# A change to a kernel

A Trainium2 kernel in Tile. Each change is traced through the code before it is run; then its result is given, and at the end why.

## The inputs

From the reference program:

~~~python
D_MODEL = 1024
BATCH = 1
SEQ = 256
DEPTH = 2
EPS = 1e-6
HEAD_DIM = 64
ATTN_Q_HEADS = 8
ATTN_KV_HEADS = 2
ATTN_GROUP = ATTN_Q_HEADS // ATTN_KV_HEADS
ATTN_WIDTH = ATTN_Q_HEADS * HEAD_DIM
KV_WIDTH = ATTN_KV_HEADS * HEAD_DIM
WINDOW = 128
ATTN_BLOCK = WINDOW
ROPE_THETA = 10000.0
SSM_HEADS = 8
SSM_HEAD_DIM = 64
SSM_WIDTH = SSM_HEADS * SSM_HEAD_DIM
SSM_GROUPS = 2
SSM_HEADS_PER_GROUP = SSM_HEADS // SSM_GROUPS
SSM_STATE = 128
CONV_WIDTH = 4
CONV_CH = SSM_WIDTH + 2 * SSM_GROUPS * SSM_STATE
CHUNK = 128
MIX_WIDTH = ATTN_WIDTH + SSM_WIDTH
IN_WIDTH = ATTN_WIDTH + 2 * KV_WIDTH + SSM_WIDTH + CONV_CH + SSM_HEADS
IN_SPLITS = [ATTN_WIDTH,
             ATTN_WIDTH + KV_WIDTH,
             ATTN_WIDTH + 2 * KV_WIDTH,
             ATTN_WIDTH + 2 * KV_WIDTH + SSM_WIDTH,
             ATTN_WIDTH + 2 * KV_WIDTH + SSM_WIDTH + CONV_CH]
FFN_DIM = 2816
N_EXPERTS = 8
TOP_K = 2
EXPERT_DIM = 3584
MOE_BLOCK = 256
N_DENSE = (DEPTH + 1) // 2
~~~

The reference program's inputs, by name, type and shape:

~~~text
x: float32 [1, 256, 1024]
c: float32 [1, 1024]
positions: int32 [1, 256]
ada_w: float32 [2, 1024, 6144]
ada_b: float32 [2, 6144]
norm_mix_g: float32 [2, 1024]
norm_ffn_g: float32 [2, 1024]
w_in: float32 [2, 1024, 2312]
w_out: float32 [2, 1024, 1024]
attn_sinks: float32 [2, 8]
conv_w: float32 [2, 4, 1024]
conv_b: float32 [2, 1024]
dt_bias: float32 [2, 8]
a_log: float32 [2, 8]
d_skip: float32 [2, 8]
ssm_norm_g: float32 [2, 512]
ffn_w_gate: float32 [1, 1024, 2816]
ffn_w_up: float32 [1, 1024, 2816]
ffn_w_down: float32 [1, 2816, 1024]
router_w: float32 [1, 1024, 8]
moe_w_gate: float32 [1, 8, 1024, 3584]
moe_w_up: float32 [1, 8, 1024, 3584]
moe_w_down: float32 [1, 8, 3584, 1024]
final_norm_g: float32 [1024]
~~~

## The kernel

This version passes the check below. Parts that the changes do not touch are left out, as marked.

~~~python
import numpy as np
from contextlib import ExitStack
import concourse.bass as bass
import concourse.tile as tile
from concourse import mybir
F32 = mybir.dt.float32
F32R = mybir.dt.float32r
I32 = mybir.dt.int32
U32 = mybir.dt.uint32
AF = mybir.ActivationFunctionType
OP = mybir.AluOpType
AX = mybir.AxisListType
P = 128
D = 1024
KT = D // P
T = 256
DEPTH = 2
EPS = 1e-6
IN_W = 2312
FFN = 2816
NE = 8
ED = 3584
CAP = P
NEG = -1.0e30
RAW = 2080
RAW_BUFS = 8
SPLIT_BUFS = 5
LOOK = 3
DT_Y = 2
DEC_Y = 1
LATE_I = 1
SM_LIMIT = 38
LIMIT = 168
HP_LIMIT = 50
LATE_LIMIT = 300
TWO_PI = [6.28125, 0.0019340515136718750, 1.25590001e-06, 1.15e-12]
def two_pi_parts():
    left = 2.0 * np.pi
    parts = []
    for bits in (9, 11, 11):
        e = np.floor(np.log2(left))
        q = 2.0 ** (e - bits + 1)
        v = np.floor(left / q) * q
        parts.append(float(v))
        left -= v
    parts.append(float(np.float32(left)))
    return parts
class Weight:
    def __init__(self, parts, nk, width):
        self.parts, self.half, self.width = parts, nk // 2, width
    def _at(self, which, k):
        t = self.parts[k // self.half][which]
        o = (k % self.half) * self.width
        return t[:, o:o + self.width]
    def hi(self, k, a=0, b=None):
        return self._at(0, k)[:, a:b]
    def lo(self, k, a=0, b=None):
        return self._at(1, k)[:, a:b]
class Stream:
# ... lines 60 to 73 left out
    def pump(self):
        while self.loaded < len(self.units):
            j = self.loaded
            if self.held < RAW_BUFS:
                self.held += 1
                self.load(j, [self.raw_pool.tile([P, RAW], F32, name="raw")])
# ... lines 80 to 107 left out
    def lend(self, limit, parts):
        self.spare.append((limit, parts))
        self.pump()
    def view(self, j, a, b):
        base = 0
        for t in self.tiles[j]:
            w = t.shape[-1]
            lo, hi = max(a, base), min(b, base + w)
            if lo < hi:
                yield lo - a, t[:, lo - base:hi - base]
            base += w
    def _split(self):
# ... lines 120 to 130 left out
        hi = self.split_pool.tile([P, RAW // 2], F32R, name="hi")
        lo = self.split_pool.tile([P, RAW // 2], F32R, name="lo")
        for o, t in self.view(j, a, a + h):
            w = t.shape[-1]
            nc.scalar.activation(hi[:, o:o + w], t, AF.Copy)
            nc.vector.tensor_tensor(lo[:, o:o + w], t, hi[:, o:o + w].bitcast(F32), op=OP.subtract)
        self.parts[j].append((hi, lo))
        self.split_half += 1
        self.split_count += 1
        if self.split_half == 2:
            self.split_unit, self.split_to = None, j + 1
            self.release(j)
        return True
    def prime(self, n=LOOK):
        while self.split_count < self.used_count + n and self._split():
            pass
    def take_cols(self, tag):
        parts = self.take(tag, 2).parts
        return [[[parts[n][i][:, k * 512:(k + 1) * 512] for i in range(2)] for k in range(2)] for n in range(2)]
    def take(self, tag, nk):
        j = self.next
        u = self.units[j]
        assert u["kind"] == "w" and u["tag"] == tag, (u["tag"], tag)
        self.next += 1
        while j not in self.parts or len(self.parts[j]) < 2:
            assert self._split()
        return Weight(self.parts.pop(j), nk, u["n"] // nk)
    def used(self):
        self.used_count += 1
        self.prime()
    def take_raw(self, tag):
        j = self.next
        u = self.units[j]
        assert u["kind"] == "raw" and u["tag"] == tag, (u["tag"], tag)
        self.next += 1
        return j, self.tiles[j][0]
    def release(self, j):
        if j in self.borrowed:
            self.spare.append(self.borrowed.pop(j))
        else:
            self.held -= 1
        self.pump()
def trunk(ctx, tc, x, c, positions, ada_w, ada_b, norm_mix_g, norm_ffn_g, w_in, w_out, attn_sinks,
# ... lines 174 to 176 left out
    V, A, G, PE = nc.vector, nc.scalar, nc.gpsimd, nc.tensor
    const = ctx.enter_context(tc.tile_pool(name="const", bufs=1))
    raw_pool = ctx.enter_context(tc.tile_pool(name="raws", bufs=RAW_BUFS))
    split_pool = ctx.enter_context(tc.tile_pool(name="splits", bufs=SPLIT_BUFS))
    act = ctx.enter_context(tc.tile_pool(name="act", bufs=1))
    psum = ctx.enter_context(tc.tile_pool(name="psum", bufs=1, space=bass.MemoryType.PSUM))
    def ps(tag):
        return psum.tile([P, 512], F32, name="ps_" + tag, tag=tag, bufs={"w": 3, "m": 3, "d": 1, "a": 1}[tag])
    def bcast_rows(src, n, off=0):
        return bass.AP(tensor=src.tensor, offset=src.offset + off, ap=[[0, P], [1, n]])
    units = []
    def add_w(tag, loads, n):
        units.append(dict(kind="w", tag=tag, loads=loads, n=n))
    def add_cols(tag, w2d, c0, width):
        for kh in range(2):
            src = w2d[kh * 512:(kh + 1) * 512, c0:c0 + width].rearrange("(k p) f -> p k f", p=P)
            add_w(tag, [(0, 4 * width, src)], 4 * width)
    def add_rows(tag, w2d, r0, nrow):
        src = w2d[r0:r0 + nrow * P, :].rearrange("(k p) f -> p k f", p=P)
        add_w(tag, [(0, nrow * D, src)], nrow * D)
    def add_ada(l, g, k):
        units.append(dict(kind="raw", tag=("ada", l, g, k), n=2048,
                          loads=[(0, 2048, ada_w[l, k * P:(k + 1) * P, g * 2048:(g + 1) * 2048])]))
    WIN = [("bc", 1792, 520), ("x", 1280, 512), ("q", 0, 512), ("kv", 512, 256), ("z0", 768, 256), ("z1", 1024, 256)]
    FIRST = (0, 2, 1, 3, 4, 5, 6, 7, 8)
    FIRST_FILL = {0: (0,), 1: (1, 2, 3)}
    def win_units(l):
        out_ = []
        for tag, c0, width in WIN:
            if width == 256:
                src = w_in[l, :, c0:c0 + width].rearrange("(k p) f -> p k f", p=P)
                out_.append(lambda s=src, t=tag: add_w((t, l), [(0, 8 * 256, s)], 8 * 256))
            else:
                for kh in range(2):
                    src = w_in[l, kh * 512:(kh + 1) * 512, c0:c0 + width].rearrange("(k p) f -> p k f", p=P)
                    out_.append(lambda s=src, t=tag, w=width: add_w((t, l), [(0, 4 * w, s)], 4 * w))
        return out_
    FCH = [(i * 512, min(512, FFN - i * 512)) for i in range((FFN + 511) // 512)]
    def ffn_units():
        out_ = []
        for ci, (c0, w) in enumerate(FCH):
            for half in range(0, w, 256):
                for wt, tag in ((ffn_w_gate[0], "g"), (ffn_w_up[0], "u")):
                    src = wt[:, c0 + half:c0 + half + 256].rearrange("(k p) f -> p k f", p=P)
                    out_.append(lambda s=src, t=tag: add_w((t, "ffn"), [(0, 2048, s)], 2048))
                src = ffn_w_down[0, c0 + half:c0 + half + 256, :].rearrange("(k p) f -> p k f", p=P)
                out_.append(lambda s=src: add_w(("d", "ffn"), [(0, 2048, s)], 2048))
        return out_
    def add_ada_half(l, part, k2):
        src = ada_w[l, k2 * 2 * P:(k2 + 1) * 2 * P, 4096 + part * D:4096 + (part + 1) * D].rearrange("(k p) f -> p k f", p=P)
        units.append(dict(kind="raw", tag=("adah", l, part, k2), n=2048, loads=[(0, 2048, src)]))
    WO_ORDER = (2, 3, 0, 1)
    def wo_units(l):
        for kp in WO_ORDER:
            add_rows(("wo", l), w_out[l], kp * 256, 2)
    def add_first(half, k2):
        rows = ada_w[0, k2 * 2 * P:(k2 + 1) * 2 * P, :]
        units.append(dict(kind="raw", tag=("first", half, k2), n=2048, loads=[
            (i * D, (i + 1) * D, rows[:, i * D + half * 512:i * D + half * 512 + 512].rearrange("(k p) f -> p k f", p=P))
            for i in range(2)]))
    for k2 in range(4):
        add_first(0, k2)
    FILL = (0, 0, 1, 2, 1, 2, 1, 3, 2)
    n = 0
    win0 = win_units(0)
    for i, j in enumerate(FIRST):
        win0[j]()
        for k2 in FIRST_FILL.get(i, ()):
            add_first(1, k2)
        for _ in range(FILL[i]):
            if n < KT:
                add_ada(0, 1, n)
            else:
                add_ada_half(0, 0, n - KT)
            n += 1
    assert n == KT + 4
    wo_units(0)
    for k2 in range(4):
        add_ada_half(0, 1, k2)
    n_ffn = 3 * FFN // 256
    n_late = 3 * KT
    ada_at = [(i + 1) * n_late // n_ffn - i * n_late // n_ffn for i in range(n_ffn)]
    n = 0
    for i, f in enumerate(ffn_units()):
        f()
        for _ in range(ada_at[i]):
            add_ada(1, n // KT, n % KT)
            n += 1
    for f in win_units(1):
        f()
    wo_units(1)
    def add_down(e, ch):
        for hf in range(2):
            r0 = ch * 512 + hf * 256
            if (e, ch, hf) == (NE - 1, 6, 1):
                src = moe_w_down[0, e, r0:r0 + 256, :].rearrange("(k p) f -> p k f", p=P)
                add_w(("d", e), [(n * D, (n + 1) * D, src[:, :, n * 512:(n + 1) * 512]) for n in range(2)], 2048)
            else:
                add_rows(("d", e), moe_w_down[0, e], r0, 2)
    first_moe = len(units)
# ... lines 277 to 285 left out
    S = Stream(nc, raw_pool, split_pool, units)
    jp = const.tile([P, P], F32)
    G.iota(jp, pattern=[[1, P]], base=0, channel_multiplier=-1, allow_small_or_imprecise_dtypes=True)
    iota_t = const.tile([P, T], F32)
    G.iota(iota_t, pattern=[[1, T]], base=1, channel_multiplier=0, allow_small_or_imprecise_dtypes=True)
    ident = const.tile([P, P], F32)
    V.tensor_scalar(ident, jp, 0.0, None, op0=OP.is_equal)
    tri = const.tile([P, P], F32)
    V.tensor_scalar(tri, jp, 0.0, None, op0=OP.is_ge)
    before = const.tile([P, P], F32)
    V.tensor_scalar(before, jp, 0.0, None, op0=OP.is_gt)
    BF = mybir.dt.bfloat16
    amask2 = const.tile([P, 2, T], BF)
    amask4 = const.tile([P, 4, P], BF)
    dmask4 = const.tile([P, 4, P], BF)
    identb = const.tile([P, P], BF)
# ... lines 302 to 304 left out
    for i in range(4):
        V.tensor_scalar(amask4[:, i, :], jp, 0.0, NEG, op0=OP.is_gt, op1=OP.mult)
        V.tensor_scalar(dmask4[:, i, :], jp, 0.0, NEG, op0=OP.is_lt, op1=OP.mult)
    V.tensor_copy(identb, ident)
    ones = const.tile([P, P], F32)
    V.memset(ones, 1.0)
    sel4 = const.tile([P, 1], F32)
    V.memset(sel4, 1.0 / 32.0)
    iota8 = const.tile([P, NE], F32)
    G.iota(iota8, pattern=[[1, NE]], base=0, channel_multiplier=0, allow_small_or_imprecise_dtypes=True)
    tok1 = const.tile([P, 2], F32)
    G.iota(tok1, pattern=[[P, 2]], base=1, channel_multiplier=1, allow_small_or_imprecise_dtypes=True)
    crow = act.tile([P, D], F32, name="crow", tag="misc")[0:8, 0:P]
    nc.scalar.dma_start(crow, bass.AP(tensor=c.tensor, offset=c.offset, ap=[[P, 8], [1, P]]))
    xtok = act.tile([P, 2, D], F32, name="xtok", tag="A8")
    for b in range(2):
        nc.sync.dma_start(xtok[:, b, :], x[0, b * P:(b + 1) * P, :])
    rows1 = act.tile([P, P], F32, name="rows1", tag="sq", bufs=3)
    rows2 = act.tile([P, P], F32, name="rows2", tag="sq", bufs=3)
# ... lines 324 to 326 left out
    ct = const.tile([P, KT], F32)
    p = ps("w")
    PE.transpose(p[:, 0:8], crow, ident[0:8, 0:8])
    V.tensor_scalar(ct, p[:, 0:8], 0.5, None, op0=OP.mult)
    cth = act.tile([P, KT], F32, name="cth", tag="amp", bufs=2)
    A.activation(cth, ct, AF.Tanh)
    V.scalar_tensor_tensor(ct, cth, 1.0, ct, op0=OP.add, op1=OP.mult)
    total = act.tile([P, 2], F32, name="total", tag="ftot")
    for b in range(2):
        junk = act.tile([P, D], F32, name="junk", tag="adar")
        started = A.activation(junk, xtok[:, b, :], AF.Square, accum_out=total[:, b:b + 1])
    with tc.issue_after(started.ins):
# ... lines 339 to 345 left out
        small = const.tile([P, 4, DEPTH * 8], F32)
# ... lines 347 to 349 left out
        pos_i = const.tile([P, 2], I32)
        nc.scalar.dma_start(pos_i, bass.AP(tensor=positions.tensor, offset=positions.offset, ap=[[1, P], [P, 2]]))
        ifr = const.tile([P, 32], F32)
        nc.scalar.dma_start(ifr, bcast_rows(inv_freq, 32))
        rw = const.tile([P, KT, NE], F32)
        nc.scalar.dma_start(rw, router_w[0].rearrange("(k p) e -> p k e", p=P))
    xT = const.tile([P, KT, T], F32)
    for b in range(2):
        for h in range(2):
            p = ps("w")
            for k in range(4):
                PE.transpose(p[:, k * P:(k + 1) * P], xtok[:, b, (4 * h + k) * P:(4 * h + k + 1) * P], ident)
            V.tensor_copy(xT[:, 4 * h:4 * h + 4, b * P:(b + 1) * P], p.rearrange("p (k t) -> p k t", k=4))
    vt = const.tile([P, P], F32)
    adab = const.tile([P, 96], F32)
    aneg = const.tile([P, DEPTH * 8], F32)
    def early_vectors():
        p = ps("w")
        PE.transpose(p[:, 0:112], rows2[0:112, :], ident[0:112, 0:112])
        V.tensor_copy(adab, p[:, 0:96])
        V.tensor_copy(vt[:, 112:128], p[:, 96:112])
    def late_vectors():
        p = ps("m")
        PE.transpose(p[:, 0:104], rows1[0:104, :], ident[0:104, 0:104])
        V.tensor_copy(vt[:, 0:104], p[:, 0:104])
        half = vt[:, col["ng"]:col["cw"] + 64]
        V.tensor_scalar(half, half, 0.5, None, op0=OP.mult)
        A.activation(aneg, alog_bc, AF.Exp)
        V.tensor_scalar(aneg, aneg, -1.0, None, op0=OP.mult)
    cs2 = const.tile([P, 2, 2, 64], F32)
    def angles():
        posf = const.tile([P, 2], F32)
        V.tensor_copy(posf, pos_i)
        tp = two_pi_parts()
        tmp = act.tile([P, 8, 2, 32], F32, name="tmp", tag="rm", bufs=2)
# ... lines 385 to 387 left out
        for w_ in range(2):
            kk = tmp[:, 1 + w_]
            quarter = 0.25 if w_ == 0 else 0.0
            MAGIC = 12582912.0
            V.tensor_scalar(kk, ang, 1.0 / (2.0 * np.pi), quarter, op0=OP.mult, op1=OP.add)
            V.tensor_scalar(kk, kk, MAGIC, -MAGIC, op0=OP.add, op1=OP.add)
            r = tmp[:, 3 + w_]
            V.scalar_tensor_tensor(r, kk, -tp[0], ang, op0=OP.mult, op1=OP.add)
            for part in tp[1:]:
                V.scalar_tensor_tensor(r, kk, -part, r, op0=OP.mult, op1=OP.add)
            lim = 3.1415925
            V.tensor_scalar(r, r, quarter * 2.0 * np.pi, lim, op0=OP.add, op1=OP.min)
            V.tensor_scalar(r, r, -lim, None, op0=OP.max)
            if w_ == 0:
                A.activation(cs2[:, 0, :, 0:32], r, AF.Sin)
                V.tensor_copy(cs2[:, 0, :, 32:64], cs2[:, 0, :, 0:32])
            else:
                A.activation(cs2[:, 1, :, 32:64], r, AF.Sin)
                V.tensor_scalar(cs2[:, 1, :, 0:32], cs2[:, 1, :, 32:64], -1.0, None, op0=OP.mult)
    modT = [const.tile([P, 48], F32, name=f"modT{l}") for l in range(DEPTH)]
    ada_ps = {}
    def ada_step(l, g, k):
        j, t = S.take_raw(("ada", l, g, k))
        if k == 0:
            ada_ps[0] = ps("a")
        p = ada_ps[0]
        for i in range(4):
            PE.matmul(p[32 * i:32 * i + 32, :], ct[:, k:k + 1].to_broadcast([P, 32]), t[:, i * 512:(i + 1) * 512],
                      start=(k == 0), stop=(k == KT - 1))
        S.release(j)
        if k == KT - 1:
            ada_out(l, g, p)
    def first_step(half, k2):
        j, t = S.take_raw(("first", half, k2))
        if k2 == 0:
            ada_ps[0] = ps("a")
        p = ada_ps[0]
        for k in range(2):
            for i in range(2):
                q = k * 2 + i
                PE.matmul(p[32 * q:32 * q + 32, :], ct[:, k2 * 2 + k:k2 * 2 + k + 1].to_broadcast([P, 32]),
                          t[:, i * D + k * 512:i * D + (k + 1) * 512], start=(k2 == 0), stop=(k2 == 3))
        S.release(j)
        if k2 == 3:
            ada_ps[1] = act.tile([P, D], F32, name="adar", tag="adar")[:, 0:512]
            A.activation(ada_ps[1], p, AF.Copy)
    def first_out(half):
        r = ada_ps[1]
        p2 = ps("a")
        for i in range(4):
            PE.transpose(p2[:, i * P:(i + 1) * P], r[:, i * P:(i + 1) * P], ident)
        pv = p2.rearrange("p (j c) -> p c j", j=4)[:, 0:P:32, :]
        dst = modT[0][:, 0:16].rearrange("p (c h j) -> p h c j", c=2, h=2)[:, half]
        bias = adab[:, 0:16].rearrange("p (c h j) -> p h c j", c=2, h=2)[:, half]
        V.tensor_tensor(dst, pv[:, 0:2, :], bias, op=OP.add)
        V.tensor_tensor(dst, pv[:, 2:4, :], dst, op=OP.add)
    ada_acc = {}
    def ada_late(l, g, k):
        j, t = S.take_raw(("ada", l, g, k))
        if k == 0:
            ada_acc[g] = act.tile([P, 2048], F32, name="adacc", tag=("A8", "B8", "xbc")[g])
            V.tensor_scalar(ada_acc[g], t[:, 0:2048], ct[:, 0:1], None, op0=OP.mult)
        else:
            V.scalar_tensor_tensor(ada_acc[g], t[:, 0:2048], ct[:, k:k + 1], ada_acc[g], op0=OP.mult, op1=OP.add)
        S.release(j)
        if k == KT - 1:
            p = ps("a")
            for i in range(4):
                PE.matmul(p[32 * i:32 * i + 32, :], ones[:, 0:32], ada_acc[g][:, i * 512:(i + 1) * 512], start=True, stop=True)
            ada_out(l, g, p)
    def ada_out(l, g, p):
        r = act.tile([P, D], F32, name="adar", tag="adar")[:, 0:512]
        A.activation(r, p, AF.Copy)
        p2 = ps("a")
        for i in range(4):
            PE.transpose(p2[:, i * P:(i + 1) * P], r[:, i * P:(i + 1) * P], ident)
        pv = p2.rearrange("p (j c) -> p c j", j=4)[:, 0:P:32, :]
        V.tensor_tensor(modT[l][:, g * 16:(g + 1) * 16].rearrange("p (c j) -> p c j", c=4), pv,
                        adab[:, l * 48 + g * 16:l * 48 + (g + 1) * 16].rearrange("p (c j) -> p c j", c=4), op=OP.add)
    def ada_half(l, part, k2):
        j, t = S.take_raw(("adah", l, part, k2))
        if k2 == 0:
            ada_ps[0] = ps("a")
        p = ada_ps[0]
        for k in range(2):
            kk = k2 * 2 + k
            for i in range(2):
                q = k * 2 + i
                PE.matmul(p[32 * q:32 * q + 32, :], ct[:, kk:kk + 1].to_broadcast([P, 32]),
                          t[:, k * D + i * 512:k * D + (i + 1) * 512], start=(k2 == 0), stop=(k2 == 3))
        S.release(j)
        if k2 == 3:
            r = act.tile([P, D], F32, name="adar", tag="adar")[:, 0:512]
            A.activation(r, p, AF.Copy)
            p2 = ps("a")
            for i in range(4):
                PE.transpose(p2[:, i * P:(i + 1) * P], r[:, i * P:(i + 1) * P], ident)
            pv = p2.rearrange("p (j c) -> p c j", j=4)[:, 0:P:32, :]
            o0 = 32 + part * 8
            dst = modT[l][:, o0:o0 + 8].rearrange("p (c j) -> p c j", c=2)
            V.tensor_tensor(dst, pv[:, 0:2, :], adab[:, l * 48 + o0:l * 48 + o0 + 8].rearrange("p (c j) -> p c j", c=2), op=OP.add)
            V.tensor_tensor(dst, pv[:, 2:4, :], dst, op=OP.add)
    def mod(l, i):
        return modT[l][:, i * 8:(i + 1) * 8]
    def rsqrt(ss, scale, n, tag):
        v = act.tile([P, 2 * n], F32, name="rs_v", tag="rs_v")
        vh = v[:, n:2 * n]
        ti = act.tile([P, n], I32, name="rs_i", tag="rs_i")
        y = act.tile([P, n], I32, name="rs_y" + tag, tag="rs_y" + tag)
        t = act.tile([P, n], F32, name="rs_t", tag="rs_t")
# ... lines 498 to 508 left out
    class Norm:
        def __init__(self, total=None):
            self.p, self.total = None, total
        def add(self, k):
            if self.p is None:
                self.p = ps("m")
            sq = act.tile([P, T], F32, name="sq", tag="sq", bufs=3)
            A.activation(sq, xT[:, k, :], AF.Square)
            i = k % 4
            PE.matmul(self.p[32 * i:32 * i + 32, 0:T], ones[:, 0:32], sq, start=(k < 4), stop=(k >= 4))
        def rstd(self):
            if self.total is not None:
                return rsqrt(self.total, 1.0 / D, 2, "n")
            part = act.tile([P, T], F32, name="npart", tag="sq", bufs=3)
            A.activation(part, self.p[:, 0:T], AF.Copy)
            p2 = ps("m")
            for b in range(2):
                PE.matmul(p2[:, b:b + 1], part[:, b * P:(b + 1) * P], sel4, start=True, stop=True)
            return rsqrt(p2[:, 0:2], 1.0 / D, 2, "n")
        def rstd_bc(self):
            y = self.rstd()
            p3 = ps("m")
            for b in range(2):
                PE.matmul(p3[:, b * P:(b + 1) * P], y[:, b:b + 1].to_broadcast([P, P]), ident, start=True, stop=True)
            return p3[:, 0:T]
    def make_amp(l, which, ks=slice(0, KT)):
        amp = act.tile([P, KT], F32, name="amp", tag="amp", bufs=2)
        g = vt[:, col["nmg" if which == 0 else "nfg"] + l * 8:][:, 0:8]
        V.scalar_tensor_tensor(amp[:, ks], mod(l, 3 * which + 1)[:, ks], 1.0, g[:, ks], op0=OP.add, op1=OP.mult)
        return amp
    def modulate(norm, l, which, amp):
        h = (act.tile([P, KT, T], F32R, name="act_hi", tag="act_hi"), act.tile([P, KT, T], F32R, name="act_lo", tag="act_lo"))
        modulate_part(norm.rstd_bc(), l, which, amp, h, range(KT))
        return h
    def modulate_part(r, l, which, amp, h, ks):
        hi, lo = h
        sh = mod(l, 3 * which)
        for k in ks:
            t = act.tile([P, T], F32, name="nt", tag="sq", bufs=3)
            V.scalar_tensor_tensor(t, xT[:, k, :], amp[:, k:k + 1], r, op0=OP.mult, op1=OP.mult)
            A.activation(hi[:, k, :], t, AF.Identity, bias=sh[:, k:k + 1])
            V.scalar_tensor_tensor(lo[:, k, :], t, sh[:, k:k + 1], hi[:, k, :].bitcast(F32), op0=OP.add, op1=OP.subtract)
    def mm3(o_, s_hi, s_lo, m_hi, m_lo, start, stop):
        PE.matmul(o_, s_hi, m_hi, start=start, stop=False, skip_group_check=True)
        PE.matmul(o_, s_hi, m_lo, start=False, stop=False, skip_group_check=True)
        PE.matmul(o_, s_lo, m_hi, start=False, stop=stop, skip_group_check=True)
    chains = []
    def spawn(gen):
        chains.append([gen, 0])
    def tick(n=1):
        for _ in range(n):
            for ch in list(chains):
                if ch[1] > 0:
                    ch[1] -= 1
                    continue
                try:
                    w_ = next(ch[0])
                    ch[1] = (w_ or 1) - 1
                except StopIteration:
                    chains.remove(ch)
    def drain():
        while chains:
            tick()
    filler = []
    def fill():
        if filler:
            for f in filler.pop(0):
                f()
# ... lines 577 to 601 left out
    def feat_tile(l, h, tag):
        banks = [ps("w"), ps("w")] + [ps("m")] * (tag == "bc")
        for kh in range(2):
            feat_half(l, h, tag, banks, kh)
        return banks
# ... lines 607 to 624 left out
    def hv(t):
        return t.rearrange("p (h d) -> p h d", h=8)
    def per_head(t):
        return t[:, :, None].to_broadcast([P, 8, 64])
    def mixer(l, h, second=None, third=None):
        xbc = act.tile([P, 8, T], F32, name="xbc", tag="xbc")
        zy = act.tile([P, 2, 2, 512], F32, name="zy", tag="B8")
        zs, yv = zy[:, 0], zy[:, 1]
        xx = act.tile([P, 2, 2, 512], F32, name="xx", tag="A8")
        xs, xd = xx[:, 0], xx[:, 1]
        mix = xs.rearrange("p b (a t) -> p (b a) t", t=T)
        misc = act.tile([P, 4, T], F32, name="misc", tag="misc")
        cx = act.tile([P, 2, 512], F32, name="cx", tag="cx")
        qr = act.tile([P, 2, 512], F32, name="qr", tag="qr")
        vtok = misc[:, 0].rearrange("p (b t) -> p b t", b=2)
        kr = act.tile([P, 2, P], F32, name="kr", tag="kr")
        qT = xbc[:, 0:4, :]
        hcols = slice(l * 8, (l + 1) * 8)
        dv = act.tile([P, 6, 16], F32, name="dv", tag="dv")
        dta = act.tile([P, 16], F32, name="dta", tag="dta")
        acs = act.tile([P, 16], F32, name="acs", tag="acs")
        nacs = act.tile([P, 16], F32, name="nacs", tag="nacs")
        eac = act.tile([P, 16], F32, name="eac", tag="eac")
# ... lines 648 to 651 left out
        gs = act.tile([P, 2, 2], F32, name="gs", tag="gs")
        hp = act.tile([P, 512], F32, name="hp", tag="hp")
        dt = dv[:, 5, :]
        def rope(src, nh, b, dst):
            n = nh * 64
            m1 = act.tile([P, 512], F32, name="rm1", tag="rm", bufs=2)
            m2 = act.tile([P, 512], F32, name="rm2", tag="rm", bufs=2)
# ... lines 659 to 673 left out
        def k_chain(bs):
            for b in range(2):
                rope(bs[b][:, 0:P], 2, b, kr[:, b, :])
                A.activation(vtok[:, b, :], bs[b][:, P:2 * P], AF.Copy)
            yield 1
            p = ps("m")
            for b in range(2):
                PE.transpose(p[:, b * P:(b + 1) * P], kr[:, b, :], ident)
            yield 1
            late["kT"] = misc[:, 1]
            A.activation(late["kT"], p[:, 0:T], AF.Copy)
            ready.add("k")
        def attn_unit(n, g, hf):
# ... lines 687 to 689 left out
            sm = act.tile([P, 512], F32, name="sm", tag="sm", bufs=4)
# ... lines 691 to 700 left out
            st = act.tile([P, 4, 4], F32, name="st", tag="st", bufs=3)
# ... lines 702 to 725 left out
            pt = act.tile([P, nb, nh, P], F32, name="pt", tag="pt", bufs=2)
# ... lines 727 to 758 left out
        def mix_chain(g):
            yield from wait_for("win", *(("attn",) + u for u in units_a if u[1] == g))
            mhi, mlo = mixed
            i = 2 * g
            A.activation(mhi[:, i:i + 2, :], mix[:, i:i + 2, :], AF.Copy)
            V.tensor_tensor(mlo[:, i:i + 2, :], mix[:, i:i + 2, :], mhi[:, i:i + 2, :].bitcast(F32), op=OP.subtract)
            ready.add(("mix", g))
        def conv(b0, b1, base):
# ... lines 767 to 776 left out
            for i in range(base, base + 4, 2):
                th = act.tile([P, 512], F32, name="th", tag="rm", bufs=2)
# ... lines 779 to 784 left out
        def wait_for(*keys):
            while not all(k in ready for k in keys):
                yield 1
# ... lines 788 to 843 left out
        def decay(ch, g):
# ... lines 845 to 851 left out
            mt = act.tile([P, 4, P], F32, name="mt", tag="mt" if ch == 0 else "sm", bufs=2 if ch == 0 else 4)
# ... lines 853 to 864 left out
        def x_chain(b0, b1):
# ... lines 866 to 887 left out
            for ch in range(2):
# ... lines 889 to 901 left out
                if ch == 1:
                    t_ = act.tile([P, 512], F32, name="yo", tag="rm", bufs=2)
# ... lines 904 to 966 left out
        mhi = act.tile([P, KT, T], F32R, name="mx_hi", tag="act_hi")
        mlo = act.tile([P, KT, T], F32R, name="mx_lo", tag="act_lo")
# ... lines 969 to 971 left out
    def out_proj(l, m, norm, route=None):
        mhi, mlo, ready = m
        banks = [ps("w"), ps("w"), ps("w"), ps("d")]
        for n, kp in enumerate(WO_ORDER):
            while (("mix", kp) if kp < 2 else ("ssm", kp - 2)) not in ready:
                tick()
            if l == 1 and n == 0:
                assert {"y", "k", "qt"} <= ready
                S.lend(first_moe + LIMIT, lambda: [act.tile([P, D], F32, name="slot", tag=t) for t in ("cx", "qr")])
            w = S.take(("wo", l), 2)
            if n == 3 and route:
                route.prepare()
                S.lend(first_moe + LATE_LIMIT, lambda: [act.tile([P, D], F32, name="slot", tag=t) for t in ("misc", "adar")])
            for k in range(2):
                kk_ = 2 * kp + k
                last = n == 3 and k == 1
                for m_ in range(8):
                    b = banks[m_ // 2][:, (m_ % 2) * T:(m_ % 2 + 1) * T]
                    mm3(b, w.hi(k, m_ * P, (m_ + 1) * P), w.lo(k, m_ * P, (m_ + 1) * P), mhi[:, kk_, :], mlo[:, kk_, :],
                        n == 0 and k == 0 and m_ % 2 == 0, last)
                    if last:
                        V.scalar_tensor_tensor(xT[:, m_, :], b, mod(l, 2)[:, m_:m_ + 1], xT[:, m_, :], op0=OP.mult, op1=OP.add)
                        norm.add(m_)
                        if route:
                            route.add(m_)
                    if m_ == 3:
                        tick()
                S.used()
                tick()
        assert not chains
    def ffn(h, fill):
        hi, lo = h
        fill = list(fill)
        dn = [ps("w"), ps("w"), ps("w"), ps("d")]
        nh = FFN // 256
        count = [0]
        def filler():
            count[0] += 1
            for _ in range(ada_at[count[0] - 1]):
                fill.pop(0)()
        def proj(tag, i):
            b = ps("m")
            w = S.take((tag, "ffn"), 8)
            for hf in range(2):
                for m_ in range(2):
                    for k in range(4 * hf, 4 * hf + 4):
                        mm3(b[:, m_ * T:(m_ + 1) * T], w.hi(k, m_ * P, (m_ + 1) * P), w.lo(k, m_ * P, (m_ + 1) * P),
                            hi[:, k, :], lo[:, k, :], k == 0 and m_ == 0, k == KT - 1)
                S.used()
            filler()
            return b
        def down(i, hh, hl):
            w = S.take(("d", "ffn"), 2)
            for k in range(2):
                for m_ in range(8):
                    mm3(dn[m_ // 2][:, (m_ % 2) * T:(m_ % 2 + 1) * T], w.hi(k, m_ * P, (m_ + 1) * P),
                        w.lo(k, m_ * P, (m_ + 1) * P), hh[:, k, :], hl[:, k, :],
                        i == 0 and k == 0 and m_ % 2 == 0, i == nh - 1 and k == 1)
                S.used()
            filler()
        for i in range(nh):
            g = proj("g", i)
            u = proj("u", i)
            sg = act.tile([P, 512], F32, name="sg", tag="rm", bufs=2)
            A.activation(sg, g, AF.Silu)
            V.tensor_tensor(sg, sg, u, op=OP.mult)
            hh = act.tile([P, 2, T], F32R, name="hh", tag="mt", bufs=2)
            hl = act.tile([P, 2, T], F32R, name="hl", tag="pt", bufs=2)
            sgv = sg.rearrange("p (a b) -> p a b", a=2)
            A.activation(hh, sgv, AF.Copy)
            V.tensor_tensor(hl, sgv, hh.bitcast(F32), op=OP.subtract)
            down(i, hh, hl)
        assert not fill
        return dn
    def overflow(cnt_i, slot, gfull, htok_h, htok_l):
        ecol = act.tile([P, 1], F32, name="ecol", tag="ecol")
        V.memset(ecol, 0.0)
        cnt = nc.values_load(cnt_i[0:1, 0:1], min_val=0, max_val=T)
        with tc.If(cnt > CAP):
            with tc.For_i(0, NE, 1) as e:
                overflow_expert(e, ecol, slot, gfull, htok_h, htok_l)
    def overflow_expert(e, ecol, slot, gfull, htok_h, htok_l):
        sel = act.tile([P, NE], F32, name="osel", tag="osel")
        V.tensor_scalar(sel, iota8, ecol, None, op0=OP.is_equal)
        junk = act.tile([P, NE], F32, name="ojunk", tag="ojunk")
        so = act.tile([P, 2], F32, name="oso", tag="oso")
        mvo = act.tile([P, 2, 2], F32, name="omv", tag="omv")
        oh = act.tile([P, 2, P], F32, name="ooh", tag="kr")
# ... lines 1060 to 1065 left out
        V.tensor_scalar(ecol, ecol, 1.0, None, op0=OP.add)
# ... lines 1067 to 1069 left out
        info = act.tile([P, 2], F32, name="oinfo", tag="oinfo")
        V.tensor_copy(info, p_[:, 0:2])
        xg = act.tile([P, KT, P], F32, name="oxg", tag="xbc")
# ... lines 1073 to 1080 left out
        def load(w, r0, c0):
            t = act.tile([P, 512], F32, name="ow", tag="sm", bufs=4)
            nc.sync.dma_start(t, w[0, bass.ds(e, 1), r0:r0 + P, c0:c0 + 512].rearrange("e p f -> p (e f)"))
            return t
        y = (ps("w"), ps("m"))
        for ch in range(7):
# ... lines 1087 to 1092 left out
            sg = act.tile([P, 512], F32, name="osg", tag="mt", bufs=2)
# ... lines 1094 to 1098 left out
            ht = act.tile([P, 512], F32, name="oht_", tag="pt", bufs=2)
# ... lines 1100 to 1104 left out
        yt = act.tile([P, 2, 512], F32, name="oys", tag="qr")
# ... lines 1106 to 1108 left out
        oht = act.tile([P, T], F32, name="ooht", tag="sq", bufs=3)
# ... lines 1110 to 1114 left out
    class Route:
        def __init__(self, amp, norm):
            self.amp, self.norm = amp, norm
        def prepare(self):
            amp, sh = self.amp, mod(1, 3)
            xr = act.tile([P, 2, KT, P], F32, name="xr", tag="xbc")
# ... lines 1121 to 1123 left out
            self.rwa = act.tile([P, 8, KT, NE], F32, name="rwa", tag="hp")[:, 0]
            V.tensor_tensor(self.rwa, rw, amp[:, :, None].to_broadcast([P, KT, NE]), op=OP.mult)
            self.lb = act.tile([P, NE], F32, name="lb", tag="lb")
            self.mv = act.tile([P, 2, NE, 2], F32, name="mv", tag="mv")
# ... lines 1128 to 1140 left out
        def add(self, k):
            for b in range(2):
                PE.matmul(self.lg[:, b * NE:(b + 1) * NE], xT[:, k, b * P:(b + 1) * P], self.rwa[:, k, :],
                          start=(k == 0 and b == 0), stop=(k == KT - 1), skip_group_check=True)
            if k % 4 == 3:
                hf = k // 4
                for b in range(2):
                    p_ = ps("d" if hf and b else "w")
                    for j in range(4):
                        PE.matmul(p_[:, j * P:(j + 1) * P], xT[:, hf * 4 + j, b * P:(b + 1) * P], self.diag[:, hf * 4 + j, :],
                                  start=True, stop=True)
                    self.xp.append((hf, b, p_))
    def moe(route):
        r = route.norm.rstd()
        lo8 = act.tile([P, 2, NE], F32, name="lo8", tag="lo8")
        mx = act.tile([P, 2, 8], F32, name="mx8", tag="mx8")
        ix = act.tile([P, 2, 8], U32, name="ix8", tag="ix8")
        gg = act.tile([P, 2, 2], F32, name="gg", tag="gg")
        dd = act.tile([P, 3, 2], F32, name="dd", tag="dd")
        oh8 = act.tile([P, 2, 2, NE], F32, name="oh8", tag="oh8")
        og8 = act.tile([P, 2, 2, NE], F32, name="og8", tag="og8")
        gfull = act.tile([P, 2, NE], F32, name="gfull", tag="gfull")
        msk = act.tile([P, 2, NE], F32, name="msk", tag="msk")
        slot = act.tile([P, 2, NE], F32, name="slot", tag="slot")
# ... lines 1165 to 1178 left out
        htok_h = act.tile([P, 2, D], F32R, name="htok_h", tag="A8")
        htok_l = act.tile([P, 2, D], F32R, name="htok_l", tag="B8")
        for hf, b, p_ in route.xp:
            sl = slice(hf * 512, (hf + 1) * 512)
            t = act.tile([P, 512], F32, name="ht", tag="sm", bufs=4)
# ... lines 1184 to 1186 left out
        S.lend(first_moe + LIMIT, lambda: [act.tile([P, 2 * D], F32, name="slot", tag="xbc")])
        S.lend(first_moe + SM_LIMIT, lambda: [act.tile([P, 512], F32, name="slot", tag="sm", bufs=4) for _ in range(4)])
# ... lines 1189 to 1197 left out
        cmax = act.tile([P, 1], F32, name="cmax", tag="cmax")
# ... lines 1199 to 1202 left out
        cnt_i = act.tile([P, 1], I32, name="cnt_i", tag="cnt_i")
        V.tensor_copy(cnt_i, cmax)
        inf = act.tile([P, NE, 2], F32, name="inf", tag="inf")
        def onehot(e):
            oh = act.tile([P, 2, 2, P], F32R, name="oh", tag="hp")
            for q in range(2):
                for b in range(2):
                    V.tensor_scalar(oh[:, b, q, :], iota_t[:, 0:P], slot[:, b, e + q:e + q + 1], None, op0=OP.is_equal)
            return oh
        def info(e, oh):
            p_ = ps("m")
            for q in range(2):
                for b in range(2):
                    PE.matmul(p_[:, q * 2:q * 2 + 2], oh[:, b, q, :].bitcast(F32), mv[:, b, e + q, :],
                              start=(b == 0), stop=(b == 1))
            V.tensor_copy(inf[:, e:e + 2, :], p_[:, 0:4].rearrange("p (q c) -> p q c", q=2))
        xg = [act.tile([P, KT, 2, P], F32R, name=t, tag=t) for t in ("act_hi", "act_lo")]
# ... lines 1220 to 1232 left out
        def gather(e, oh):
            return [lambda k2=k2: gather_part(oh, k2) for k2 in range(4)] + [lambda: info(e, oh)]
        pend = []
        def step_pend():
            if pend:
                pend.pop(0)()
# ... lines 1239 to 1253 left out
        def transp(sg):
            p_ = ps("m")
            for j in range(4):
                PE.transpose(p_[:, j * P:(j + 1) * P], sg[:, j * P:(j + 1) * P], ident)
            hh = act.tile([P, 4, P], F32R, name="hh", tag="mt", bufs=2)
            hl = act.tile([P, 4, P], F32R, name="hl", tag="pt", bufs=2)
            pv = p_.rearrange("p (j s) -> p j s", j=4)
            A.activation(hh, pv, AF.Copy)
            V.tensor_tensor(hl, pv, hh.bitcast(F32), op=OP.subtract)
            return hh, hl
# ... lines 1264 to 1278 left out
        def combine(e, y):
            gcol = inf[:, e, 1:2]
            yh, yl = [], []
            for n_ in range(2):
                yh.append(act.tile([P, 512], F32R, name="yh", tag="sm", bufs=4))
                yl.append(act.tile([P, 512], F32R, name="yl", tag="sm", bufs=4))
                A.activation(yh[n_], y[n_], AF.Copy, scale=gcol)
                V.scalar_tensor_tensor(yl[n_], y[n_], gcol, yh[n_].bitcast(F32), op0=OP.mult, op1=OP.subtract)
            oht = act.tile([P, T], F32R, name="oht", tag="kr")
            V.tensor_scalar(oht, iota_t, inf[:, e, 0:1], None, op0=OP.is_equal)
            def piece(m2):
                p_ = ps("m")
                for k in range(2):
                    m_ = m2 * 2 + k
                    c0 = m_ % 4 * P
                    PE.matmul(p_[:, k * T:(k + 1) * T], yh[m_ // 4][:, c0:c0 + P], oht, start=True, stop=False)
                    PE.matmul(p_[:, k * T:(k + 1) * T], yl[m_ // 4][:, c0:c0 + P], oht, start=False, stop=True)
                for k in range(2):
                    m_ = m2 * 2 + k
                    V.scalar_tensor_tensor(xT[:, m_, :], p_[:, k * T:(k + 1) * T], mod(1, 5)[:, m_:m_ + 1], xT[:, m_, :],
                                           op0=OP.mult, op1=OP.add)
# ... lines 1300 to 1302 left out
        for e in range(NE):
            if e == 4:
                overflow(cnt_i, slot, gfull, htok_h, htok_l)
                S.lend(first_moe + LATE_LIMIT, lambda: [act.tile([P, D], F32, name="slot", tag=t) for t in ("cx", "qr")])
                S.lend(first_moe + LATE_LIMIT, lambda: [act.tile([P, 2 * D], F32, name="slot", tag="xbc")])
            parts = gather(0, onehot(0)) if e == 0 else ()
            if e == 0:
                parts.append(lambda: S.lend(first_moe + HP_LIMIT, lambda: [
                    act.tile([P, 512], F32, name="slot", tag=t, bufs=b) for t, b in (("hp", 1), ("rm", 2), ("mt", 2), ("pt", 2))]))
            for ch in range(7):
# ... lines 1313 to 1324 left out
                sg = act.tile([P, 512], F32, name="sg", tag="rm", bufs=2)
# ... lines 1326 to 1339 left out
                prev = (sg, e, ch, y)
        assert not pend
        finish(prev[1], prev[3], fin, inf, lambda: down(prev[1], prev[2], prev[3], *tail))
    def prefinish(e, inf):
        rows = act.tile([P, 2, D], F32, name="rows", tag="xbc")
        gate, fgb = rows[:, 0], rows[:, 1]
        nc.scalar.dma_start(fgb, bcast_rows(final_norm_g, D))
        for hf in range(2):
            p_ = ps("m")
            for k in range(4):
                kk_ = hf * 4 + k
                PE.matmul(p_[:, k * P:(k + 1) * P], mod(1, 5)[:, kk_:kk_ + 1].to_broadcast([P, P]), ident, start=True, stop=True)
            A.activation(gate[:, hf * 512:(hf + 1) * 512], p_, AF.Copy)
        oht = act.tile([P, T], F32R, name="oht", tag="kr")
        V.tensor_scalar(oht, iota_t, inf[:, e, 0:1], None, op0=OP.is_equal)
        banks = {}
        for hf, b in ((0, 0), (0, 1), (1, 0)):
            banks[hf, b] = ps("w" if hf else "m")
            xbank(hf, b, banks[hf, b])
        return gate, fgb, oht, banks
    def xbank(hf, b, p_):
        for k in range(4):
            PE.matmul(p_[:, k * P:(k + 1) * P], xT[:, hf * 4 + k, b * P:(b + 1) * P], ident,
                      start=(k == 0), stop=False, skip_group_check=True)
    def finish(e, y, fin, inf, last_down):
# ... lines 1365 to 1369 left out
        ot = act.tile([P, 2, D], F32, name="ot", tag="A8")
        ss = act.tile([P, 2, 2], F32, name="fss", tag="gs")
        sq = act.tile([P, D], F32, name="fsq", tag="adar")[:, 0:512]
        yhs = act.tile([P, 2, 512], F32R, name="yhs", tag="qr")
        for hf in range(2):
            sl = slice(hf * 512, (hf + 1) * 512)
            t = act.tile([P, 512], F32, name="yt", tag="sm", bufs=4)
            yh = yhs[:, hf]
            yl = act.tile([P, 512], F32R, name="yl", tag="rm", bufs=2)
            V.scalar_tensor_tensor(t, y[hf], gcol, gate[:, sl], op0=OP.mult, op1=OP.mult)
            A.activation(yh, t, AF.Copy)
            V.tensor_tensor(yl, t, yh.bitcast(F32), op=OP.subtract)
            for b in range(2):
# ... lines 1383 to 1387 left out
        tot = act.tile([P, 2], F32, name="ftot", tag="ftot")
        V.tensor_tensor(tot, ss[:, :, 0], ss[:, :, 1], op=OP.add)
        r = rsqrt(tot, 1.0 / D, 2, "n")
        for b in range(2):
            for hf in range(2):
                sl = slice(hf * 512, (hf + 1) * 512)
                if hf:
                    A.activation(ot[:, b, sl], ot[:, b, sl], AF.Copy, scale=r[:, b:b + 1])
                else:
                    V.tensor_scalar(ot[:, b, sl], ot[:, b, sl], r[:, b:b + 1], None, op0=OP.mult)
                nc.sync.dma_start(out[0, b * P:(b + 1) * P, sl], ot[:, b, sl])
    rbc = Norm(total).rstd_bc()
    for k2 in range(4):
# ... lines 1401 to 1403 left out
    h = (act.tile([P, KT, T], F32R, name="act_hi", tag="act_hi"), act.tile([P, KT, T], F32R, name="act_lo", tag="act_lo"))
# ... lines 1405 to 1407 left out
    def second():
        first_out(1)
        late_vectors()
        amps.append(make_amp(0, 0, slice(4, KT)))
    def third():
        modulate_part(rbc, 0, 0, amps[0], h, range(4, KT))
    steps = [lambda k=k: ada_step(0, 1, k) for k in range(KT)] + [lambda k2=k2: ada_half(0, 0, k2) for k2 in range(4)]
    for n in FILL:
        filler.append(steps[:n])
        steps = steps[n:]
    m = mixer(0, h, second, third)
    norm = Norm()
    out_proj(0, m, norm)
    amp = make_amp(0, 1)
    h = modulate(norm, 0, 1, amp)
    for k2 in range(4):
        ada_half(0, 1, k2)
    dn = ffn(h, [lambda n=n: ada_late(1, n // KT, n % KT) for n in range(n_late)])
    norm = Norm()
    for m_ in range(8):
        V.scalar_tensor_tensor(xT[:, m_, :], dn[m_ // 2][:, (m_ % 2) * T:(m_ % 2 + 1) * T], mod(0, 5)[:, m_:m_ + 1],
                               xT[:, m_, :], op0=OP.mult, op1=OP.add)
        norm.add(m_)
# ... lines 1431 to 1437 left out
_INS = ["x", "c", "positions", "ada_w", "ada_b", "norm_mix_g", "norm_ffn_g", "w_in", "w_out", "attn_sinks", "conv_w",
        "conv_b", "dt_bias", "a_log", "d_skip", "ssm_norm_g", "ffn_w_gate", "ffn_w_up", "ffn_w_down", "router_w",
        "moe_w_gate", "moe_w_up", "moe_w_down", "final_norm_g"]
def inv_freq_table():
    return (10000.0 ** (-np.arange(0, 64, 2) / 64.0)).astype(np.float32)
def kernel(**inputs):
# ... lines 1444 to 1447 left out
    for name in _INS:
        a = np.ascontiguousarray(inputs[name])
        arrays["in_" + name] = a
        args.append(nc.dram_tensor("in_" + name, a.shape, mybir.dt.from_np(a.dtype), kind="ExternalInput").ap())
    f = inv_freq_table()
    arrays["in_inv_freq"] = f
    args.append(nc.dram_tensor("in_inv_freq", f.shape, mybir.dt.from_np(f.dtype), kind="ExternalInput").ap())
    args.append(nc.dram_tensor("out_0", (1, T, D), F32, kind="ExternalOutput").ap())
# ... lines 1456 to 1460 left out
~~~

## The check

Each version is built for the chip and then run in the instruction-level simulator with its race detector on. The run must end, and the outputs must be finite and agree with the reference within bounds. A version can fail by a data race, a semaphore race, a deadlock, NaN or inf, wrong values, a read of memory that it has not written, or a refusal by the build. The simulator fills memory that was never written with NaN and refuses most reads of bytes that still belong to an earlier tile. Tile gives a tile its slot at its first write; tiles of one tag take their slots in the order in which the code first writes them, while other ready work may be reordered; a deadlock over slots is found when the kernel is built.

## Change 1, to the kernel above

~~~diff
--- before.py
+++ after.py
@@ -236,7 +236,7 @@
             for i in range(2)]))
     for k2 in range(4):
         add_first(0, k2)
-    FILL = (0, 0, 1, 2, 1, 2, 1, 3, 2)
+    FILL = (0, 0, 1, 1, 1, 2, 1, 1, 1)
     n = 0
     win0 = win_units(0)
     for i, j in enumerate(FIRST):
@@ -244,23 +244,23 @@
         for k2 in FIRST_FILL.get(i, ()):
             add_first(1, k2)
         for _ in range(FILL[i]):
-            if n < KT:
-                add_ada(0, 1, n)
-            else:
-                add_ada_half(0, 0, n - KT)
+            add_ada(0, 1, n)
             n += 1
-    assert n == KT + 4
+    assert n == KT
     wo_units(0)
     for k2 in range(4):
-        add_ada_half(0, 1, k2)
+        add_ada_half(0, 0, k2)
     n_ffn = 3 * FFN // 256
-    n_late = 3 * KT
+    n_late = 3 * KT + 4
     ada_at = [(i + 1) * n_late // n_ffn - i * n_late // n_ffn for i in range(n_ffn)]
     n = 0
     for i, f in enumerate(ffn_units()):
         f()
         for _ in range(ada_at[i]):
-            add_ada(1, n // KT, n % KT)
+            if n < 4:
+                add_ada_half(0, 1, n)
+            else:
+                add_ada(1, (n - 4) // KT, (n - 4) % KT)
             n += 1
     for f in win_units(1):
         f()
@@ -455,6 +455,32 @@
             for i in range(4):
                 PE.matmul(p[32 * i:32 * i + 32, :], ones[:, 0:32], ada_acc[g][:, i * 512:(i + 1) * 512], start=True, stop=True)
             ada_out(l, g, p)
+    def half_late(l, part, k2):
+        j, t = S.take_raw(("adah", l, part, k2))
+        if k2 == 0:
+            ada_acc[3] = act.tile([P, D], F32, name="adacc", tag="cx")
+        acc = ada_acc[3]
+        for k in range(2):
+            kk = k2 * 2 + k
+            tk = t[:, k * D:(k + 1) * D]
+            if kk == 0:
+                V.tensor_scalar(acc, tk, ct[:, 0:1], None, op0=OP.mult)
+            else:
+                V.scalar_tensor_tensor(acc, tk, ct[:, kk:kk + 1], acc, op0=OP.mult, op1=OP.add)
+        S.release(j)
+        if k2 == 3:
+            p = ps("a")
+            for i in range(2):
+                PE.matmul(p[32 * i:32 * i + 32, :], ones[:, 0:32], acc[:, i * 512:(i + 1) * 512], start=True, stop=True)
+            r = act.tile([P, D], F32, name="adar", tag="adar")
+            A.activation(r[0:64, 0:512], p[0:64, :], AF.Copy)
+            p2 = ps("a")
+            for i in range(4):
+                PE.transpose(p2[:, i * P:i * P + 64], r[0:64, i * P:(i + 1) * P], ident[0:64, 0:64])
+            pv = p2.rearrange("p (j c) -> p c j", j=4)[:, 0:64:32, :]
+            o0 = 32 + part * 8
+            V.tensor_tensor(modT[l][:, o0:o0 + 8].rearrange("p (c j) -> p c j", c=2), pv,
+                            adab[:, l * 48 + o0:l * 48 + o0 + 8].rearrange("p (c j) -> p c j", c=2), op=OP.add)
     def ada_out(l, g, p):
         r = act.tile([P, D], F32, name="adar", tag="adar")[:, 0:512]
         A.activation(r, p, AF.Copy)
@@ -1411,18 +1437,19 @@
         amps.append(make_amp(0, 0, slice(4, KT)))
     def third():
         modulate_part(rbc, 0, 0, amps[0], h, range(4, KT))
-    steps = [lambda k=k: ada_step(0, 1, k) for k in range(KT)] + [lambda k2=k2: ada_half(0, 0, k2) for k2 in range(4)]
+    steps = [lambda k=k: ada_step(0, 1, k) for k in range(KT)]
     for n in FILL:
         filler.append(steps[:n])
         steps = steps[n:]
     m = mixer(0, h, second, third)
     norm = Norm()
     out_proj(0, m, norm)
+    for k2 in range(4):
+        ada_half(0, 0, k2)
     amp = make_amp(0, 1)
     h = modulate(norm, 0, 1, amp)
-    for k2 in range(4):
-        ada_half(0, 1, k2)
-    dn = ffn(h, [lambda n=n: ada_late(1, n // KT, n % KT) for n in range(n_late)])
+    dn = ffn(h, [lambda k2=k2: half_late(0, 1, k2) for k2 in range(4)] +
+             [lambda n=n: ada_late(1, n // KT, n % KT) for n in range(3 * KT)])
     norm = Norm()
     for m_ in range(8):
         V.scalar_tensor_tensor(xT[:, m_, :], dn[m_ // 2][:, (m_ % 2) * T:(m_ % 2 + 1) * T], mod(0, 5)[:, m_:m_ + 1],
~~~

### Trace

1. The hunks in order.
 - `FILL` becomes `(0, 0, 1, 1, 1, 2, 1, 1, 1)`, fixing how many `add_ada(0, 1, n)` units follow each first-layer input weight unit.
 - The unit builder puts only `add_ada(0, 1, n)` there, moves `add_ada_half(0, 0, k2)` behind `wo_units(0)`, sets `n_late = 3 * KT + 4`, and puts `add_ada_half(0, 1, n)` at the front of the units mixed into the FFN.
 - New `half_late`: SBUF tag `cx` (accumulator), tag `adar`, PSUM tag `a` twice, and `modT[l]` columns `o0:o0+8`.
 - `steps` has 8 entries, `ada_half(0, 0, ·)` runs after `out_proj(0, ...)`, and the FFN fill list starts with four `half_late` calls.

2. `FILL` count. The sum is 0+0+1+1+1+2+1+1+1 = 8 = `KT`, so `assert n == KT` holds. There are nine entries, as before, and `FIRST` has nine. On the consumer side `filler.append(steps[:n])` cuts the 8 steps with the same tuple: trip 0 gives none, trip 2 gives step 0, trip 5 gives steps 3 and 4, trip 8 gives step 7. The producer puts k = 3, 4 after unit 5 and k = 7 after unit 8. The tag assertion of `take_raw` is satisfied at each.

3. Could the first `ada_step` take the `a` bank before `first_out(1)` has used it? `a` has one buffer. `first_step(1, ·)` is placed by `FIRST_FILL` at positions 0 and 1, unaltered, and the first three entries of `FILL` are still 0, 0, 1. The opening of the `a` group by `ada_step(0, 1, 0)` therefore stays at its place relative to `second()`. The old schedule kept `a` in use to position 8 through `ada_half(0, 0, 3)`; now `ada_step(0, 1, 7)` closes it at position 8 through `ada_out`. No longer occupation results.

4. Does anything read columns that now arrive later? `ada_out(0, 1, p)` writes `modT[0][:, 16:32]`, that is `mod(0, 2)` and `mod(0, 3)`. `mod(0, 2)` is read in `out_proj`, and `mod(0, 3)` in `modulate(norm, 0, 1, amp)`; both come later in the code than `mixer`. The mixer's own modulation uses `mod(0, 0)` and `mod(0, 1)`, columns 0 to 15, from `first_out`. Closed for the printed lines.

5. Moved half. `ada_half(0, 0, ·)` writes o0 = 32, columns 32:40 = `mod(0, 4)`. `make_amp(0, 1)` reads `mod(l, 3 * which + 1)` = `mod(0, 4)`. The new loop stands before `amp = make_amp(0, 1)`, so write precedes read. The units are four `wo`, then `("adah", 0, 0, 0..3)`, then FFN; `out_proj` takes four `wo`, then the loop takes the four halves. The order matches. Its `a` bank is free, since `ada_out` ended in the mixer; the norm being held sits in an `m` bank.

6. FFN unit order. `n_ffn` = 3·2816//256 = 33, `n_late` = 28. `ada_at[0]` = 28//33 - 0 = 0; `ada_at[1]` = 56//33 = 1; `ada_at[32]` = 28 - 896//33 = 28 - 27 = 1. The sum telescopes to 28. The builder emits n = 0..3 as `("adah", 0, 1, n)`, n = 4 as `("ada", 1, 0, 0)`, n = 27 as `("ada", 1, 2, 7)`. The fill list has 4 + 24 = 28 closures in that order, and `filler()` pops `ada_at[count[0] - 1]` after each of 33 calls. `assert not fill` holds, because `n_late` and `3 * KT` are kept apart in the call.

7. Does the stream stall with four more raw units? At most one raw unit follows each FFN weight unit, and each is released right after its reads. `pump` loads up to `RAW_BUFS` = 8 in order, and `_split` releases a weight unit after its second half. A weight needed next in the FFN has at most one raw unit immediately before it (the first FFN weight has the four halves), already taken by then. `load` and part of `_split` are left out; the printed ordering gives no cycle.

8. `half_late` data. The unit is `[(0, 2048, src)]` with `p k f`, so `t[:, k * D:(k + 1) * D]` holds weight rows (2·k2+k)·128+p and 1024 output columns; 2048 fits in 2080. Trips: k2 = 0, k = 0 gives kk = 0, an overwrite of all of `acc`; k2 = 0, k = 1 adds with `ct[:, 1:2]`; k2 = 2, k = 1 adds kk = 5; k2 = 3, k = 1 adds kk = 7. `acc` is written in full before its first read. Key 3 of `ada_acc` is not touched by `ada_late`, whose g is 0, 1, 2. Loans of other tags start only in layer 1's `out_proj`, after all these units were taken.

9. Tag `cx`. The tile is 1024 fp32 = 4 KiB, the size of `[P, 2, 512]`. First writes run mixer 0 `cx`, this accumulator, mixer 1 `cx`. Mixer 0's chains have ended by `assert not chains` in `out_proj`; the accumulator's last reader is a matmul inside the FFN. Could mixer 1 wait on it in a cycle? Its reader precedes mixer 1 in code and depends only on the accumulator, `ones` and `a`. There is no cycle and no new space.

10. PSUM shapes. Two matmuls write `p[0:32, :]` and `p[32:64, :]`, 512 columns each, K = 128, at legal column starts. ScalarE reads only `p[0:64, :]`, exactly what was written. The Trainium skill's PSUM page says `first_mm` clears bits per bank and written quadrant; the two outputs lie in different quadrants, each a single matmul, so neither loses a sum.

11. Transposes. Input `r[0:64, i*128:(i+1)*128]` with `ident[0:64, 0:64]` gives `[128, 64]`, the size of `p2[:, i*128:i*128+64]`. i = 3 writes columns 384 to 447. `r[0:64, 0:512]` was written by the copy, so every byte read is this tile's. The view selects c = 0 and 32 per j: columns 0, 32, 128, 160, 256, 288, 384, 416, all written. Would the unwritten columns 64..127 of a block be read? The slice `0:64:32` stops short of them. The bank switch from `p` to `p2` is ordered by the copy's read, and `p2` needs only `r`.

12. Values. Row 0 of `p` is the sum over partitions for columns 0..511, row 32 for 512..1023. Entry (c, j) is feature c·512 + j·128 + p, stored at column o0 + 4c + j, the layout `mod` expects. `ada_half` needed two adds because its even and odd k sit in separate quadrants; here both are already summed, so one add with the bias is complete. The result, columns 40:48 = `mod(0, 5)`, is read only after `ffn` returns; n = 3 is popped early in it.

13. Engines. VectorE works SBUF to SBUF with a `[P, 1]` scalar, and the final add has one PSUM input and one SBUF input, within the Trainium skill's limit of one PSUM tensor input for VectorE. All is fp32, so no rounding is added that matters.

14. Weighing. No fault followed from any step. The riskiest new access is the strided read of the partly written `p2`, closed by `[:, 0:64:32, :]` together with the 64-column transposes; next is the `cx` reuse, closed by `assert not chains`. The remaining doubt is left-out mixer lines that might depend on when the fill steps end. A pass is expected.

Verdict before the run: it passes the check (chance of passing: 91 in 100).

### Result

The version passed the check.

## Why change 1 passed

A near version read memory that it had not written, or went out of bounds:

~~~text
RuntimeError: Attempt to read data for sbuf tensor modT0_192 (id: 45) accessed memory that's uninitialized
~~~

From that version to this one:

~~~diff
--- before.py
+++ after.py
@@ -1445,8 +1445,8 @@
     norm = Norm()
     out_proj(0, m, norm)
+    for k2 in range(4):
+        ada_half(0, 0, k2)
     amp = make_amp(0, 1)
     h = modulate(norm, 0, 1, amp)
-    for k2 in range(4):
-        ada_half(0, 0, k2)
     dn = ffn(h, [lambda k2=k2: half_late(0, 1, k2) for k2 in range(4)] +
              [lambda n=n: ada_late(1, n // KT, n % KT) for n in range(3 * KT)])
~~~

The place most easily broken is where scale `mod(0, 4)`, columns 32:40 of `modT[0]`, gets its value. Before the change, `ada_half(0, 0, ·)` ran from the `steps` list inside the mixer, which protected the later read. The change drops it from `steps`, so the only writer is the new loop after `out_proj(0, m, norm)`.

`make_amp(0, 1)` reads `mod(l, 3 * which + 1)`, which is `mod(0, 4)`. In this version the loop stands above `amp = make_amp(0, 1)`, and the last trip, `k2 == 3`, writes `dst = modT[l][:, o0:o0 + 8]` with o0 = 32 before that read.

The near version has the same loop below `modulate`. Its only differing lines are that placement, and its message names `modT0_192` as uninitialized. The read is the one in `make_amp`: the moved loop writes only columns 32:40, while `mod(0, 3)`, used by `modulate`, comes from `ada_out(0, 1, p)` in the mixer.

The deciding rule comes from the code and the message: dependencies follow the order in which the code issues reads and writes, so a read issued before its writer meets unwritten bytes. The stream order is not the cause, since four `wo` units, four halves and then the FFN units are taken in the same sequence in both versions.

On a chip. No chip run of this version is shown, and a pass in the simulator leaves that open.

The trace in hindsight. The forecast was right. Step 5 decided it: columns 32:40 are `mod(0, 4)`, and the loop precedes `make_amp(0, 1)`. The near version's message confirms that this order carries the risk. Step 14 ranked the strided `p2` read as the riskiest access instead; the run shows that it was sound, and settles its doubt about the left-out mixer lines and the fill steps for the simulator only. Steps 4 and 7 rested partly on left-out lines, of the mixer and of `load` and `_split`.

To carry over. When a change moves the producer of part of a modulation table out of an earlier phase, work out the exact columns it writes and check that its last write is issued above every call that reads those columns, here `make_amp`.
